# A change to a kernel

A Trainium2 kernel in Tile. Each change is traced through the code before it is run; then its result is given, and at the end why.

## The inputs

From the reference program:

~~~python
D_MODEL = 1024
BATCH = 1
SEQ = 512
DEPTH = 1
N_HEADS = 8
HEAD_DIM = 64
N_KV_HEADS = 2
IDX_HEADS = 8
IDX_DIM = 64
TOPK_MAX = 256
Q_BLOCK = 64
N_BUCKETS = 32
MAX_DISTANCE = 128
D_RNN = D_MODEL
N_RNN_BLOCKS = 8
RNN_BLOCK = D_RNN // N_RNN_BLOCKS
RNN_CONV = 4
LRU_C = 8.0
D_FF = 2816
FFN_CONV = 3
EPS = 1e-6
ATTN_WIDTH = N_HEADS * HEAD_DIM
KV_WIDTH = N_KV_HEADS * HEAD_DIM
SPLITS = (ATTN_WIDTH, KV_WIDTH, KV_WIDTH, IDX_HEADS * IDX_DIM, IDX_DIM, IDX_HEADS, D_RNN, D_RNN, D_MODEL, D_MODEL)
N_IN = 5448
kernel_name = "hybrid_dsa_rglru_convffn_block"
_drawn_inputs = setup_inputs
def setup_inputs(seed: int = 0) -> dict:
    key = jax.random.key(seed)
    ks = jax.random.split(key, 32)
    f32 = jnp.float32
    def nrm(k, shape, scale):
        return jax.random.normal(k, shape, f32) * scale
    L = DEPTH
    a0 = jax.random.uniform(ks[13], (L, D_RNN), f32, 0.9, 0.999)
    p = a0 ** (1.0 / LRU_C)
    lam = jnp.log(p) - jnp.log1p(-p)
    return {
        "x": nrm(ks[0], (BATCH, SEQ, D_MODEL), 1.0),
        "c": nrm(ks[1], (BATCH, D_MODEL), 1.0),
        "w_ada": nrm(ks[2], (L, D_MODEL, 6 * D_MODEL), D_MODEL ** -0.5),
        "b_ada": nrm(ks[3], (L, 6 * D_MODEL), 0.02),
        "g_mix": 1.0 + nrm(ks[4], (L, D_MODEL), 0.02),
        "w_in": nrm(ks[5], (L, D_MODEL, N_IN), D_MODEL ** -0.5),
        "b_in": nrm(ks[6], (L, N_IN), 0.01),
        "rel_bias": nrm(ks[7], (N_BUCKETS, N_HEADS), 0.5),
        "conv_rnn_w": nrm(ks[8], (L, RNN_CONV, D_RNN), RNN_CONV ** -0.5),
        "conv_rnn_b": nrm(ks[9], (L, D_RNN), 0.01),
        "w_rg": nrm(ks[10], (L, N_RNN_BLOCKS, RNN_BLOCK, RNN_BLOCK), RNN_BLOCK ** -0.5),
        "b_rg": nrm(ks[11], (L, D_RNN), 0.01),
        "w_ig": nrm(ks[12], (L, N_RNN_BLOCKS, RNN_BLOCK, RNN_BLOCK), RNN_BLOCK ** -0.5),
        "b_ig": nrm(ks[14], (L, D_RNN), 0.01),
        "lru_lambda": lam,
        "w_o_attn": nrm(ks[15], (L, ATTN_WIDTH, D_MODEL), ATTN_WIDTH ** -0.5),
        "w_o_rnn": nrm(ks[16], (L, D_RNN, D_MODEL), D_RNN ** -0.5),
        "w_out": nrm(ks[17], (L, D_MODEL, D_MODEL), D_MODEL ** -0.5),
        "g_ffn": 1.0 + nrm(ks[18], (L, D_MODEL), 0.02),
        "w_up": nrm(ks[19], (L, D_MODEL, 2 * D_FF), D_MODEL ** -0.5),
        "conv_ffn_w": nrm(ks[20], (L, FFN_CONV, 2 * D_FF), FFN_CONV ** -0.5),
        "conv_ffn_b": nrm(ks[21], (L, 2 * D_FF), 0.01),
        "w_down": nrm(ks[22], (L, D_FF, D_MODEL), D_FF ** -0.5),
        "g_final": 1.0 + nrm(ks[23], (D_MODEL,), 0.02),
    }
def setup_inputs(seed=0):
    import zlib
    import numpy as np
    out = dict(_drawn_inputs(seed))
    spreads = {}
    factors = {'g_mix': 3.336,
     'b_in': 4.363,
     'conv_rnn_b': 5.063,
     'b_rg': 41.531,
     'b_ig': 24.481,
     'g_ffn': 5.802,
     'conv_ffn_b': 25.825,
     'g_final': 8.503}
    for name, (base, spread) in spreads.items():
        noise = np.random.default_rng([zlib.crc32(name.encode()), seed]).standard_normal(out[name].shape)
        drawn = base * np.exp(spread * noise) if base else spread * noise
        out[name] = __import__('jax').numpy.asarray(drawn.astype(out[name].dtype))
    for name, factor in factors.items():
        out[name] = (out[name] * factor).astype(out[name].dtype)
    return out
~~~

## The kernel

This version passes the check below. Parts that the changes do not touch are left out, as marked.

~~~python
import math
from contextlib import ExitStack
import numpy as np
import concourse.bass as bass
import concourse.tile as tile
from concourse import mybir
from concourse._compat import with_exitstack
from concourse.masks import make_identity
F32 = mybir.dt.float32
F32R = mybir.dt.float32r
AF = mybir.ActivationFunctionType
ALU = mybir.AluOpType
D = 1024
S = 512
KT = D // 128
TT = S // 128
D_FF = 2816
FT = D_FF // 128
EPS = 1e-6
NSEL = 128
N_BUCKETS = 32
MAX_DISTANCE = 128
OFF_Q, OFF_K, OFF_V, OFF_QI, OFF_KI, OFF_XR, OFF_YR, OFF_GA, OFF_GB = (
    0, 512, 640, 768, 1280, 1352, 2376, 3400, 4424)
FILL = -3.0e38
TAKEN = -3.4e38
MASKED = -1.0e30
G0 = [("xr", j) for j in range(4)] + [("yr", j) for j in range(3)]
REST = [("yr", 3), ("qi", 0), ("xr", 4), ("qi", 1), ("yr", 4), ("qi", 2), ("xr", 5), ("qi", 3), ("yr", 5), ("kw", 0),
        ("xr", 6), ("k", 0), ("yr", 6), ("v", 0), ("xr", 7), ("q", 0), ("yr", 7), ("q", 1), ("q", 2), ("q", 3)]
REST += [("gb", j) for j in range(8)] + [("ga", j) for j in range(8)]
TILES = G0 + REST
SLOTS = {"W": 3, "w": 6, "t": 75, "b": 8}
SHAPES = {"W": [128, 2048], "w": [128, 1024], "t": [128, 512], "b": [128, 512]}
INFLATE = 1.6
HORIZON = 40.0
EARLY = 3
LAST = 5
ADA0 = 24
ISTEP = {1: 8.0, 2: 36.0, 3: 75.0}
IW = {1: 18.0, 2: 30.0, 3: 45.0}
ASTEP = {0: 62.0, 1: 80.0, 2: 105.0, 3: 145.0}
AW = [8.0, 10.0, 14.0, 17.0]
def tile_columns(kind, j):
    if kind == "q":
        return list(range(OFF_Q + 64 * j, OFF_Q + 64 * j + 64)) + \
            list(range(OFF_Q + 64 * (j + 4), OFF_Q + 64 * (j + 4) + 64))
    if kind == "kw":
        return list(range(OFF_KI, OFF_KI + 72)) + [-1] * 56
    base = {"k": OFF_K, "v": OFF_V, "qi": OFF_QI, "xr": OFF_XR, "yr": OFF_YR,
            "ga": OFF_GA, "gb": OFF_GB}[kind]
    return list(range(base + 128 * j, base + 128 * j + 128))
_COLS = {}
# ... lines 54 to 58 left out
NCOLS = _n
class Buf:
    def __init__(self, kind, shape, dtype, name, reserve=0):
        self.kind, self.shape, self.dtype, self.name, self.reserve = kind, tuple(shape), dtype, name, reserve
        self.real = None
        self.users = []
        self.first = None
        self.left = 0
        self.end = 0.0
    def __getitem__(self, idx):
        return View(self, self.box(idx), ())[idx]
    def box(self, idx=()):
        if not isinstance(idx, tuple):
            idx = (idx,)
        out = []
        for d, n in enumerate(self.shape):
            i = idx[d] if d < len(idx) else slice(None)
            out.append((i, i + 1) if isinstance(i, int) else i.indices(n)[:2])
        return out
    @property
    def all(self):
        return View(self, self.box(), ())
class View:
    def __init__(self, buf, box, ops):
        self.buf, self.bx, self.ops = buf, box, ops
    def _add(self, f):
        return View(self.buf, self.bx, self.ops + (f,))
    def __getitem__(self, idx):
        return self._add(lambda a: a[idx])
    def bitcast(self, dt):
        return self._add(lambda a: a.bitcast(dt))
    def rearrange(self, s, **kw):
        return self._add(lambda a: a.rearrange(s, **kw))
    def ap(self):
        a = self.buf.real
        for f in self.ops:
            a = f(a)
        return a
def vw(a):
    return a.all if isinstance(a, Buf) else a
def real(a):
    if isinstance(a, Buf):
        return a.real
    return a.ap() if isinstance(a, View) else a
def overlap(a, b):
    return all(x[0] < y[1] and y[0] < x[1] for x, y in zip(a, b))
SETS = {"Exp": (0,), "Tanh": (0, 2, 11, 18), "Sigmoid": (2,), "Sqrt": (3,), "Gelu_apprx_tanh": (11,), "Silu": (18,)}
# ... lines 106 to 108 left out
LAT = {"pe": {"pe": 0.0, "act": 0.2, "dve": 0.2, "pool": 0.2, "sp": 0.2},
# ... lines 110 to 113 left out
class Plan:
    def __init__(self):
        self.ops = []
        self.fix = None
        self.soft = None
        self.hor = HORIZON
        self.after = 0.0
    def op(self, engs, reads, writes, emit, func=None, hold=(), n=1, tag="", follow=None):
        o = Op()
        o.engs, o.emit, o.func = engs, emit, func
        o.n, o.tag = n, tag
        o.soft, o.hor, o.after = self.soft, self.hor, self.after
        o.idx, o.fixed, o.succ = len(self.ops), self.fix, []
        deps, bufs = {follow} - {None}, []
        o.weak = set()
        for is_w, vs in ((False, reads), (True, writes)):
            for v in vs:
                if v is None or not isinstance(v, (Buf, View)):
                    continue
                v = vw(v)
                b = v.buf
                for box, w, p in b.users:
                    if (w or is_w) and overlap(box, v.bx):
                        deps.add(p)
        for is_w, vs in ((False, reads), (True, writes)):
            for v in vs:
                if v is None or not isinstance(v, (Buf, View)):
                    continue
                v = vw(v)
                v.buf.users.append((v.bx, is_w, o))
                if v.buf not in bufs:
                    bufs.append(v.buf)
        bufs += hold
        deps.discard(o)
        for b in bufs:
            if b.first is None:
                b.first = o
            elif b.kind in SLOTS and b.first not in deps:
                o.weak.add(b.first)
        deps.discard(o)
        o.weak -= deps
        deps |= o.weak
        o.deps, o.bufs = deps, bufs
        for p in deps:
            p.succ.append(o)
        self.ops.append(o)
        return o
    def order(self):
# ... lines 162 to 197 left out
        def slot_time(o, now):
# ... lines 199 to 204 left out
            for k, (n, r) in need.items():
                q = fifo[k]
                if k in ("W", "w"):
                    if q[0] is not o:
                        return None
                elif r:
                    i = 0
                    while i < r and i < len(q) and q[i] is not o:
# ... lines 213 to 304 left out
def block_kernel(ctx: ExitStack, tc: tile.TileContext, x, cols, wada1, wada2, win0, win, wgate,
                 wo_rnn, wo_attn, w_out, w_up, w_down, rows, rel_bias, onehot, out):
    nc = tc.nc
    const = ctx.enter_context(tc.tile_pool(name="const", bufs=1))
    pools = {"W": ctx.enter_context(tc.tile_pool(name="big", bufs=SLOTS["W"])),
             "w": ctx.enter_context(tc.tile_pool(name="wpool", bufs=SLOTS["w"])),
             "t": ctx.enter_context(tc.tile_pool(name="tp", bufs=SLOTS["t"])),
             "s": ctx.enter_context(tc.tile_pool(name="sm", bufs=24)),
             "b": ctx.enter_context(tc.tile_pool(name="pp", bufs=SLOTS["b"], space=bass.MemoryType.PSUM)),
             "d": ctx.enter_context(tc.tile_pool(name="dr", bufs=1, space=bass.MemoryType.DRAM)),
             "c": const}
    P = Plan()
    uid = [0]
    def buf(kind, shape, dtype, name, reserve=0):
        uid[0] += 1
        return Buf(kind, shape, dtype, f"{name}_{uid[0]}", reserve)
    def t2(dt=F32, shape=(128, 512), name="t"):
        return buf("t", shape, dt, name, 10)
    def bank(reserve=0):
        return buf("b", (128, 512), F32, "ps", reserve)
    def small(shape=(128, 8), name="s"):
        return buf("s", shape, F32, name)
    def cst(shape, name):
        return buf("c", shape, F32, name)
    def alloc(b):
        if b.real is None:
            tag = {"c": b.name, "s": f"s{b.shape[1]}", "d": b.name}.get(b.kind, b.kind)
            b.real = pools[b.kind].tile(list(b.shape), b.dtype, name=b.name, tag=tag)
    def width(v):
        v = vw(v)
        n = 1
        for lo, hi in v.bx[1:]:
            n *= hi - lo
        return n
    def is_ps(v):
        return isinstance(v, (Buf, View)) and vw(v).buf.kind == "b"
    ENG = {"dve": nc.vector, "pool": nc.gpsimd, "act": nc.scalar}
    def dma(dst, src, nbytes, reads=()):
        P.op({"sp": max(0.5, nbytes / 360e3)}, list(reads), [dst],
             lambda e: nc.sync.dma_start(real(dst), src() if callable(src) else src))
    def act(dst, src, func, bias=0.0, scale=1.0, accum=None, hold=()):
        n = width(src)
        cost = 0.04 + 0.00094 * n + 0.093 * sum(isinstance(v, (Buf, View)) for v in (bias, scale, accum))
        kw = {}
        def emit(e):
            if isinstance(bias, (Buf, View)) or bias:
                kw["bias"] = real(bias)
            if isinstance(scale, (Buf, View)) or scale != 1.0:
                kw["scale"] = real(scale)
            if accum is not None:
                kw["accum_out"] = real(accum)
            nc.scalar.activation(real(dst), real(src), func, **kw)
        P.op({"act": cost}, [src, bias, scale], [dst, accum], emit, func=func.name, hold=hold, n=1 + (accum is not None), tag="act")
    def tt(dst, a, b, op, engs=("dve",)):
        n = max(width(a), width(b))
        c = {"dve": 0.07 + 0.00104 * n, "pool": 0.03 + 0.00234 * n}
        P.op({e: c[e] for e in engs}, [a, b], [dst],
             lambda e: ENG[e].tensor_tensor(real(dst), real(a), real(b), op=op), tag="tt")
    def stt(dst, a, s, b, op0, op1):
        n = width(dst)
        P.op({"dve": 0.07 + 0.00116 * n}, [a, s, b], [dst],
             lambda e: nc.vector.scalar_tensor_tensor(real(dst), real(a), real(s), real(b), op0=op0, op1=op1), tag="stt")
    def ts(dst, a, s1, s2, op0, op1=None, engs=("dve",)):
        n = width(dst)
        per = 0.00104 if is_ps(a) else 0.00053
        c = {"dve": 0.07 + per * n + 0.06 * sum(isinstance(v, (Buf, View)) for v in (s1, s2)),
             "pool": 0.05 + 0.0014 * n}
        kw = {} if op1 is None else {"op1": op1}
        P.op({e: c[e] for e in engs}, [a, s1, s2], [dst],
             lambda e: ENG[e].tensor_scalar(real(dst), real(a), real(s1), real(s2), op0=op0, **kw), tag="ts")
    def affine(dst, src, scale, shift):
        n = width(dst)
        def emit(e):
            if e == "act":
                nc.scalar.activation(real(dst), real(src), AF.Identity, bias=real(shift), scale=real(scale))
            else:
                nc.vector.tensor_scalar(real(dst), real(src), real(scale), real(shift), op0=ALU.mult, op1=ALU.add)
        P.op({"act": 0.226 + 0.00094 * n, "dve": 0.19 + 0.00104 * n}, [src, scale, shift], [dst], emit, tag="aff")
    def square(junk, v, accum, engs=("act", "dve")):
        n = width(v)
        c = {"act": 0.133 + 0.00094 * n, "dve": 0.07 + 0.00104 * n}
        def emit(e):
            if e == "act":
                nc.scalar.activation(real(junk), real(v), AF.Square, accum_out=real(accum))
            else:
                nc.vector.scalar_tensor_tensor(real(junk), real(v), 1.0, real(v), op0=ALU.mult, op1=ALU.mult,
                                               accum_out=real(accum))
        P.op({e: c[e] for e in engs}, [v], [junk, accum], emit, n={"act": 2, "dve": 1}, tag="sq")
    def scaled(dst, src, s):
        n = width(src)
        def emit(e):
            if e == "act":
                nc.scalar.activation(real(dst), real(src), AF.Copy, scale=real(s))
            else:
                nc.vector.tensor_scalar(real(dst), real(src), real(s), None, op0=ALU.mult)
        P.op({"act": 0.133 + 0.00094 * n, "dve": 0.13 + 0.00053 * n}, [src, s], [dst], emit, tag="sc")
    def vop(cost, reads, writes, fn, eng="dve", n=1):
        P.op({eng: cost}, reads, writes, lambda e: fn(), n=n, tag="vop")
    def mm(group):
        cost = 0.0
        reads, writes = [], []
        for ps, a, b, st, sp in group:
            n = width(b)
            fp = vw(b).buf.dtype == F32
            cost += max(0.107, 0.00042 * n) if not fp else max(0.214, 0.00168 * n)
            reads += [a, b]
            writes.append(ps)
        def emit(e):
            for ps, a, b, st, sp in group:
                nc.tensor.matmul(real(ps), real(a), real(b), start=st, stop=sp)
        P.op({"pe": cost}, reads, writes, emit, n=sum(1 + (vw(g[2]).buf.dtype == F32) for g in group), tag="mm")
    def mm3(ps, wh, wl, xh, xl, first, last):
        mm([(ps, wh, xh, first, False), (ps, wh, xl, False, False), (ps, wl, xh, False, last)])
    def mm_pair(two):
        group = []
        for k, (a, b) in enumerate(((1, 3), (1, 4), (2, 3))):
            group += [(t[0], t[a], t[b], k == 0, k == 2) for t in two]
        mm(group)
    def transposes(ps, srcs, follow=None):
        def emit(e):
            for i, s in enumerate(srcs):
                nc.tensor.transpose(real(ps[:, i * 128:(i + 1) * 128]), real(s), real(ident))
        return P.op({"pe": 0.109 * len(srcs)}, list(srcs) + [ident], [ps[:, :128 * len(srcs)]], emit, n=len(srcs),
                    tag="tr", follow=follow)
    def split(hi, lo, full, engs=("dve",)):
        act(hi, full, AF.Copy, hold=[vw(lo).buf])
        tt(lo, full, vw(hi).bitcast(F32), ALU.subtract, engs)
    clock = [16.0]
    def planned(us):
        P.fix = clock[0]
        clock[0] += us
    ct = cst((128, NCOLS), "ct")
    def col(name, j=0, n=1):
        o, w = _COLS[name]
        return ct[:, o + j:o + j + n]
    P.soft = -60.0
    dma(ct, cols, 128 * 4 * NCOLS)
    P.soft = None
    ident, ones, mhalf = cst((128, 128), "ident"), cst((128, 128), "ones"), cst((128, 1), "mhalf")
    def mk_ident():
        nc.gpsimd.memset(real(ident), 0.0)
        nc.gpsimd.affine_select(real(ident), real(ident), pattern=[[-1, 128]], compare_op=ALU.not_equal, fill=1.0,
                                base=0, channel_multiplier=1)
    vop(0.5, [], [ident], mk_ident, "pool", 2)
    vop(0.15, [], [ones], lambda: nc.vector.memset(real(ones), 1.0))
    vop(0.05, [], [mhalf], lambda: nc.vector.memset(real(mhalf), -0.5))
    xt = [[t2(name="x") for _ in range(2)] for _ in range(TT)]
    for t in range(TT):
        for h in range(2):
            P.soft = -59.0 + 2 * t + h
            dma(xt[t][h], x[t * 128:(t + 1) * 128, h * 512:(h + 1) * 512], 1 << 18)
    P.soft = 0.0
    csil, crow = cst((128, 8), "csil"), cst((128, 1024), "crow")
    act(csil, col("c", 0, 8), AF.Silu)
    for h in range(2):
        ps = bank()
        for k in range(4):
            dg = t2(shape=(128, 128), name="dg")
            ts(dg, ident, csil[:, 4 * h + k:4 * h + k + 1], None, ALU.mult, engs=("dve", "pool"))
            mm([(ps[:, k * 128:(k + 1) * 128], ones, dg, True, True)])
        act(crow[:, h * 512:(h + 1) * 512], ps, AF.Copy)
    P.soft = None
    def rstd_of(halves):
        parts = [small((128, 1), "ss") for _ in halves]
        ms = small((128, 1), "ms")
        for h, v in enumerate(halves):
            square(t2(name="junk")[:, :width(v)], v, parts[h])
            if h == 0:
                ts(ms, parts[0], 1.0 / D, EPS, ALU.mult, ALU.add)
            else:
                stt(ms, parts[h], 1.0 / D, ms, ALU.mult, ALU.add)
        r = small((128, 1), "rstd")
        vop(0.46, [ms, mhalf], [r],
            lambda: nc.gpsimd.tensor_tensor(real(r), real(ms), real(mhalf), op=ALU.pow), "pool")
        return r
    def normed(halves, after=0.0):
        r = rstd_of(halves)
        o = [t2(name="xs") for _ in range(2)]
        scaled(o[0], halves[0], r)
        P.after = after
        scaled(o[1], halves[1], r)
        P.after = 0.0
        return o
    def dots(dst, raw, e):
        r = raw[:, e, :]
        vop(1.3, [r, crow], [r, dst], lambda: nc.vector.scalar_tensor_tensor(
            real(r), real(r), 1.0, real(crow), op0=ALU.mult, op1=ALU.mult, accum_out=real(dst)))
    sc1p, modc = cst((128, 16), "sc1p"), cst((128, 32), "modc")
    ts(sc1p[:, 0:8], col("b_ada", 8, 8), 1.0, None, ALU.add)
    ts(sc1p[:, 8:16], col("b_ada", 32, 8), 1.0, None, ALU.add)
    def block_of(src, t, kt):
        return src[t][kt // 4][:, (kt % 4) * 128:(kt % 4) * 128 + 128]
    last_tr = [None]
    def modulate(src, kt, scale, shift):
        ps = bank(7)
        last_tr[0] = transposes(ps, [block_of(src, t, kt) for t in range(TT)], last_tr[0])
        full = t2(name="xf")
        act(full, ps, AF.Identity, scale=scale, bias=shift)
        hi, lo = t2(F32R, name="xh"), t2(F32R, name="xl")
        split(hi, lo, full)
        return hi, lo
    xs = [normed(xt[t], 14.0) for t in range(TT)]
    xn = []
    g0ps = [bank() for _ in G0]
    n0 = len(G0) * 128
    for kt in range(KT):
# ... lines 511 to 526 left out
        dots(sc, raw, 1)
        stt(modc[:, 8 + kt:9 + kt], sc, sc1p[:, kt:kt + 1], col("g_mix", kt), ALU.add, ALU.mult)
        dots(sh, raw, 0)
        tt(modc[:, kt:kt + 1], sh, col("b_ada", kt), ALU.add)
# ... lines 531 to 536 left out
        xn.append(modulate(xs, kt, modc[:, 8 + kt:9 + kt], modc[:, kt:kt + 1]))
        for n in range(len(G0)):
            c = slice(n % 4 * 128, n % 4 * 128 + 128)
            planned(0.65)
            mm3(g0ps[n], ws[n // 4][0][:, c], ws[n // 4][1][:, c], xn[kt][0], xn[kt][1], kt == 0, kt == KT - 1)
            P.fix = None
    P.after = 30.0
    sp8 = cst((128, 16), "sp8")
    lam = col("lam", 0, 8)
    u1, s1, s2, q1, mx = (cst((128, 8), n) for n in ("u1", "s1", "s2", "q1", "mx"))
    stt(u1, lam, -1.0, lam, ALU.mult, ALU.max)
    act(u1, u1, AF.Exp, scale=-1.0)
    ts(s1, u1, 2.0, None, ALU.add)
    vop(0.12, [s1], [s1], lambda: nc.vector.reciprocal(real(s1), real(s1)))
    tt(s1, s1, u1, ALU.mult)
    tt(s2, s1, s1, ALU.mult)
    ts(q1, s2, 1.0 / 19.0, None, ALU.mult)
    for n in (17, 15, 13, 11, 9, 7, 5, 3):
        stt(q1, q1, 1.0 / n, s2, ALU.add, ALU.mult)
    stt(q1, q1, 1.0, s1, ALU.add, ALU.mult)
    ts(mx, lam, -1.0, 0.0, ALU.mult, ALU.max)
    stt(mx, q1, 2.0, mx, ALU.mult, ALU.add)
    ts(sp8[:, 0:8], mx, 8.0, None, ALU.mult)
    ts(sp8[:, 8:16], mx, -8.0, None, ALU.mult)
    cbias, cedge, bw = cst((128, 8), "cbias"), cst((128, 24), "cedge"), cst((128, 32), "bw")
    for k in range(4):
        tt(bw[:, 8 * k:8 * k + 8], col("cw", 8 * k, 8), col("b_xr", 0, 8), ALU.mult)
    edge = [cedge.all.rearrange("p (j k) -> p k j", k=3)[:, k, :] for k in range(3)]
    ts(edge[2], bw[:, 0:8], 1.0, None, ALU.mult)
    tt(edge[1], bw[:, 0:8], bw[:, 8:16], ALU.add)
    tt(edge[0], edge[1], bw[:, 16:24], ALU.add)
    tt(cbias, edge[0], bw[:, 24:32], ALU.add)
    tt(cbias, cbias, col("cb", 0, 8), ALU.add)
    P.after = 0.0
    P.soft = 50.0
    graw = buf("W", (128, 8, 256), F32, "graw")
    dma(graw, wgate, 1 << 20)
    wg = []
    for a in range(4):
        hi, lo = t2(F32R, (128, 2, 256), "wgh"), t2(F32R, (128, 2, 256), "wgl")
        split(hi, lo, graw[:, 2 * a:2 * a + 2, :])
        wg.append((hi, lo))
    P.soft = None
    byname = {e: (e[0], e[1], win, n // 2, n % 2, KT) for n, e in enumerate(REST)}
    order = [byname[e] for e in REST if e[0] not in ("ga", "gb")]
    order += [byname["gb", j] for j in range(8)] + [byname["ga", j] for j in range(8)]
    order += [("wr", j, wo_rnn, j // 2, j % 2, KT) for j in range(8)]
    order += [("wa", j, wo_attn, j // 2, j % 2, 4) for j in range(8)]
    raws = {}
    def wtile(src, c, sub, nk):
        key = (id(src), c)
        if key not in raws:
            raws[key] = buf("W", (128, nk, 256), F32, "wr")
            dma(raws[key], src[c], 128 * nk * 256 * 4)
        hi, lo = buf("w", (128, nk, 128), F32R, "wh"), buf("w", (128, nk, 128), F32R, "wl")
        split(hi, lo, raws[key][:, :, sub * 128:(sub + 1) * 128])
        return hi, lo
    def proj(hi, lo, rhs, nk):
        ps = bank()
        for k in range(nk):
            planned(0.65)
            mm3(ps, hi[:, k, :], lo[:, k, :], rhs[k][0], rhs[k][1], k == 0, k == nk - 1)
            P.fix = None
        return ps
    bidx = {t: n for n, t in enumerate(TILES)}
    def bcol(kind, j):
        return col("b_in", bidx[kind, j])
    def evac_full(ps, kind, j):
        f = t2(name=kind)
        act(f, ps, AF.Identity, bias=bcol(kind, j))
        return f
    def evac_split(ps, kind, j):
        hi, lo = t2(F32R, name=kind + "h"), t2(F32R, name=kind + "l")
        act(hi, ps, AF.Identity, bias=bcol(kind, j))
        stt(lo, ps, bcol(kind, j), vw(hi).bitcast(F32), ALU.add, ALU.subtract)
        return hi, lo
    R = {}
    def rnn_x(j, ps):
        P.soft = clock[0] + 10.0
        xc = t2(name="xc")
        act(xc, ps, AF.Identity, scale=col("cw", 24 + j), bias=cbias[:, j:j + 1])
        for k in (2, 1, 0):
            s = 3 - k
            stt(xc[:, s:], ps[:, :S - s], col("cw", 8 * k + j), xc[:, s:], ALU.mult, ALU.add)
        tt(xc[:, 0:3], xc[:, 0:3], cedge[:, 3 * j:3 * j + 3], ALU.subtract)
        R[j] = xc
    yg = {}
    rnn = [None] * 8
    def take_y(j, ps):
        P.soft = clock[0] + 10.0
        yg[j] = evac_full(ps, "yr", j)
    def rnn_batch(js):
        base = clock[0] + 2.0
        def at(us):
            P.soft, P.hor = base + us, 1.0
        g = {}
        at(0.0)
        for j in js:
            xc = R[j]
            hi, lo = t2(F32R, name="xch"), t2(F32R, name="xcl")
            split(hi, lo, xc)
            whi, wlo = wg[j // 2]
            for e, b in ((0, "b_rg"), (1, "b_ig")):
                p = bank(2)
                c = slice(e * 128, (e + 1) * 128)
                mm3(p, whi[:, j % 2, c], wlo[:, j % 2, c], hi, lo, True, True)
                g[j, e] = t2(name="rg")
                act(g[j, e], p, AF.Sigmoid, bias=col(b, j))
            clock[0] += 1.3
        am = {}
        for j in js:
            at(5.0)
            r, u, xc = g[j, 0], g[j, 1], R[j]
            tt(u, u, xc, ALU.mult, ("dve", "pool"))
            t, a, m = t2(name="t"), t2(name="a"), t2(name="m")
            act(t, r, AF.Tanh, scale=sp8[:, j:j + 1])
            at(7.0)
            act(a, r, AF.Exp, scale=sp8[:, 8 + j:9 + j])
            tt(m, a, a, ALU.mult, ("dve", "pool"))
            stt(m, m, 1.0, t, ALU.add, ALU.mult)
            am[j] = (a, m)
        for j in js:
            a, m = am[j]
            u = g[j, 1]
            at(11.0)
            act(m, m, AF.Sqrt)
            tt(u, u, m, ALU.mult, ("dve", "pool"))
            h = t2(name="h")
            vop(0.61, [a, u], [h], lambda h=h, a=a, u=u: nc.vector.tensor_tensor_scan(
                real(h), real(a), real(u), 0.0, op0=ALU.mult, op1=ALU.add))
            y = yg[j]
            at(14.0)
            act(y, y, AF.Gelu_apprx_tanh)
            tt(y, y, h, ALU.mult, ("dve", "pool"))
            P.soft, P.hor = None, 20.0
            hi, lo = t2(F32R, name="rh"), t2(F32R, name="rl")
            split(hi, lo, y)
            rnn[j] = (hi, lo)
        P.soft, P.hor = None, HORIZON
    got = {}
    def idx_scores(i, wi):
        W = 128 * (i + 1)
        acc = t2(name="sc")
        kh, kl = got["kw", 0]
        c = slice(i * 128, (i + 1) * 128)
        for j in range(4):
            qh, ql = got["qi", j]
            pair = [(bank(2), slice(64 * e, 64 * e + 64)) for e in range(2)]
            mm_pair([(ps[:, :W], qh[r, c], ql[r, c], kh[r, :W], kl[r, :W]) for ps, r in pair])
            for e in range(2):
                h, ps = 2 * j + e, pair[e][0]
                rl = t2(name="rl")
                act(rl[:, :W], ps[:, :W], AF.Relu, scale=0.125)
                w = wi[:, 8 * i + h:8 * i + h + 1]
                if h == 0:
                    ts(acc[:, :W], rl[:, :W], w, None, ALU.mult)
                else:
                    stt(acc[:, :W], rl[:, :W], w, acc[:, :W], ALU.mult, ALU.add)
        d = acc[:, W - 128:W]
        vop(0.3, [d], [d], lambda: nc.gpsimd.affine_select(
            real(d), real(d), pattern=[[-1, 128]], compare_op=ALU.is_ge, fill=FILL, base=0, channel_multiplier=1), "pool")
        return acc
    def topk(i, acc):
        W = 128 * (i + 1)
        a = acc[:, :W]
        s0 = P.soft + 4.0
        for n in range(NSEL // 8):
            P.soft = s0 + IW[i] * n / 16
            m8 = small(name="m8")
            vop(0.07 + 0.00104 * W, [a], [m8], lambda m8=m8: nc.vector.max(real(m8), real(a)))
            vop(0.07 + 0.00104 * W, [a, m8], [a], lambda m8=m8: nc.vector.match_replace(real(a), real(m8), real(a), TAKEN))
        ts(a, a, -3.3e38, MASKED, ALU.is_gt, ALU.mult)
        return acc
    bt = []
    def bias_tables():
        rb = cst((128, 128), "rb")
        vop(0.15, [], [rb], lambda: nc.gpsimd.memset(real(rb), 0.0), "pool")
        dma(rb[:32, :8], rel_bias, 1024)
        scratch = buf("d", (8, 640), F32, "scratch")
        spread = buf("d", (128, 8 * 640), F32, "spread")
        for o, n in ((0, 512), (512, 128)):
            oh, g = t2(name="oh"), t2(name="g")
            dma(oh[:, :n], onehot[:, o:o + n], 128 * 4 * n)
            ps = bank()
            mm([(ps[:, :n], rb, oh[:, :n], True, True)])
            ts(g[:, :n], ps[:, :n], 8.0, None, ALU.mult)
            dma(scratch[:, o:o + n], lambda g=g, n=n: real(g[:8, :n]), 8 * 4 * n, [g[:8, :n]])
        dma(spread, lambda: real(scratch).rearrange("h u -> (h u)").unsqueeze(0).to_broadcast([128, 8 * 640]),
            128 * 640 * 32, [scratch])
        for h in range(0, 8, 2):
            b = t2(shape=(128, 2, 256), name="bt")
            def src(h=h):
                s0 = real(spread)[0:1, :]
                return bass.AP(tensor=s0.tensor, offset=s0.offset + 640 * h + 127 + 256,
                               ap=[[8 * 640 - 1, 128], [640, 2], [1, 256]])
            dma(b, src, 1 << 18, [spread])
            bt.extend([b[:, 0, :], b[:, 1, :]])
    def attn_probs(i, mask, g):
        W = 128 * (i + 1)
        out = []
        kh, kl = got["k", 0]
        c = slice(i * 128, (i + 1) * 128)
        s0 = P.soft
        for h in range(4 * g, 4 * g + 4):
            P.soft, P.hor = s0 + AW[i] * (h % 4) / 5.0, 5.0
            bm = t2(name="bm")
            near = min(W, 256)
            if W > near:
                ts(bm[:, :W - near], mask[:, :W - near], bt[h][:, 0:1], 1.0, ALU.add, ALU.mult, ("pool", "dve"))
            tt(bm[:, W - near:W], bt[h][:, 256 - near:], mask[:, W - near:W], ALU.add, ("pool",))
            r = slice(64 * (h // 4), 64 * (h // 4) + 64)
            qh, ql = got["q", h % 4]
            ps = bank(2)
            mm3(ps[:, :W], qh[r, c], ql[r, c], kh[r, :W], kl[r, :W], True, True)
            l = t2(name="l")
            nmax, sums = small((128, 1), "nmax"), small((128, 1), "sums")
            lw = l[:, :W]
            vop(0.07 + 0.00104 * W, [ps[:, :W], bm[:, :W]], [lw, nmax],
                lambda lw=lw, ps=ps, bm=bm, nmax=nmax: nc.vector.tensor_tensor_reduce(
                    real(lw), real(ps[:, :W]), real(bm[:, :W]), 0.125, -3.0e38, ALU.add, ALU.max, real(nmax)), n=2)
            ts(nmax, nmax, -1.0, None, ALU.mult)
            act(lw, lw, AF.Exp, bias=nmax, accum=sums)
            vop(0.07, [sums], [sums], lambda sums=sums: nc.vector.reciprocal(real(sums), real(sums)))
            act(lw, lw, AF.Copy, scale=sums)
            out.append(l)
        return out
    attn = []
    def attn_out(i, Pr, g):
        if not attn:
            for j in range(4):
                attn.append((t2(F32R, name="ah"), t2(F32R, name="al")))
        po = bank(3)
        vh, vl = got["vt"]
        for kb in range(i + 1):
            c = slice(kb * 128, (kb + 1) * 128)
            pt = bank(2)
            transposes(pt, [Pr[a][:, c] for a in range(4)])
            hi, lo = t2(F32R, name="pth"), t2(F32R, name="ptl")
            act(hi, pt, AF.Copy)
            tt(lo, pt, vw(hi).bitcast(F32), ALU.subtract)
            mm3(po, vh[:, c], vl[:, c], hi, lo, kb == 0, kb == i)
        r = slice(64 * g, 64 * g + 64)
        c = slice(i * 128, (i + 1) * 128)
        for a in range(4):
            hi, lo = attn[a]
            s = slice(a * 128, (a + 1) * 128)
            act(hi[r, c], po[r, s], AF.Copy)
            tt(lo[r, c], po[r, s], hi[r, c].bitcast(F32), ALU.subtract)
    ga_b = [[None, None], [None, None]]
    mid = []
    merged = []
    def consume(kind, j, ps):
        P.soft = clock[0] + 12.0
        take(kind, j, ps)
        P.soft = None
    def take(kind, j, ps):
        if kind == "xr":
            rnn_x(j, ps)
        elif kind == "yr":
            take_y(j, ps)
        elif kind in ("q", "qi", "k"):
            got[kind, j] = evac_split(ps, kind, j)
        elif kind == "kw":
            f = evac_full(ps, "kw", 0)
            hi, lo = t2(F32R, name="kih"), t2(F32R, name="kil")
            for b in range(2):
                r = slice(64 * b, 64 * b + 64)
                act(hi[r], f[0:64], AF.Copy)
                stt(lo[r], ps[0:64], bcol("kw", 0)[0:64], hi[0:64].bitcast(F32), ALU.add, ALU.subtract)
            got["kw", 0] = (hi, lo)
            wt = cst((128, 32), "wtok")
            p = bank(2)
            transposes(p, [f[:, t * 128:(t + 1) * 128] for t in range(TT)])
            ts(wt.all.rearrange("p (t h) -> p t h", h=8),
               p.all.rearrange("p (t c) -> p t c", c=128)[:, :, 64:72], float(np.float32(8 ** -0.5)), None, ALU.mult)
            got["wi"] = wt
        elif kind == "v":
            f = evac_full(ps, "v", 0)
            p = bank(2)
            transposes(p, [f[:, t * 128:(t + 1) * 128] for t in range(TT)])
            hi, lo = t2(F32R, name="vh"), t2(F32R, name="vl")
            act(hi, p, AF.Copy)
            tt(lo, p, vw(hi).bitcast(F32), ALU.subtract)
            got["vt"] = (hi, lo)
        elif kind in ("gb", "ga"):
            got[kind, j] = evac_full(ps, kind, j)
        elif kind == "wr":
            s = got["gb", j]
            tt(s, ps, s, ALU.mult)
            mid.append(s)
        elif kind == "wa":
            s = got["ga", j]
            tt(s, ps, s, ALU.mult)
            tt(s, s, mid[j], ALU.add, ("dve", "pool"))
            hi, lo = t2(F32R, name="mh"), t2(F32R, name="ml")
            split(hi, lo, s)
            merged.append((hi, lo))
    gcols = [cst((128, 8), "g1c"), cst((128, 8), "g2c")]
    def ada_rest(n):
        sec, q = n // 4, n % 4
        P.soft = clock[0] + 25.0
        raw = buf("W", (128, 2, 1024), F32, "wa")
        dma(raw, wada2[n], 1 << 20)
        for e in range(2):
            kt = 2 * q + e
            d = small((128, 1), "md")
            dots(d, raw, e)
            if sec in (0, 3):
                tt(gcols[sec // 3][:, kt:kt + 1], d, col("b_ada", 16 + kt + 24 * (sec // 3)), ALU.add)
            elif sec == 1:
                tt(modc[:, 16 + kt:17 + kt], d, col("b_ada", 24 + kt), ALU.add)
            else:
                stt(modc[:, 24 + kt:25 + kt], d, sc1p[:, 8 + kt:9 + kt], col("g_ffn", kt), ALU.add, ALU.mult)
        if sec in (0, 3) and q == 3:
            ps, g = bank(2), t2(shape=(128, 128), name="gt")
            P.op({"pe": 0.109}, [gcols[sec // 3], ident], [ps[:8, :128]],
                 lambda e: nc.tensor.transpose(real(ps[:8, :128]), real(gcols[sec // 3]), real(ident)), tag="tr")
            act(g[:8, :], ps[:8, :128], AF.Copy)
            line = buf("d", (8, 128), F32, "gline")
            dma(line, lambda: real(g[:8, :]), 4096, [g[:8, :]])
            for h in range(2):
                ga_b[sec // 3][h] = t2(name="ga")
                dma(ga_b[sec // 3][h], lambda h=h: real(line)[4 * h:4 * h + 4, :].rearrange("k p -> (k p)").unsqueeze(
                    0).to_broadcast([128, 512]), 1 << 18, [line])
        P.soft = None
    for n, (kind, j) in enumerate(G0):
        consume(kind, j, g0ps[n])
    ada_next = 0
    t0 = [0.0]
    masks = {}
    for i, (kind, j, src, c, sub, nk) in enumerate(order):
        if (kind, j) == ("qi", 0):
            bias_tables()
        hi, lo = wtile(src, c, sub, nk)
        rhs = {"wr": rnn, "wa": attn}.get(kind, xn)
        ps = proj(hi, lo, rhs, nk)
        consume(kind, j, ps)
        if (kind, j) == ("yr", 3):
            rnn_batch(range(0, 4))
        if (kind, j) == ("yr", 7):
            rnn_batch(range(4, 8))
        if (kind, j) == ("ga", 7):
            P.soft, P.hor = clock[0] + 1.0, 1.0
            for n in range(8):
                for e in ("gb", "ga"):
                    act(got[e, n], got[e, n], AF.Sigmoid)
            P.soft, P.hor = None, HORIZON
        if kind in ("gb", "ga"):
            clock[0] += 2.9
        if (kind, j) == ("kw", 0):
            t0[0] = clock[0]
            for t in (1, 2, 3):
                P.soft, P.hor = t0[0] + ISTEP[t], 20.0
                acc = idx_scores(t, got["wi"])
                masks[t] = topk(t, acc)
            P.soft, P.hor = None, HORIZON
        if (kind, j) == ("q", 3):
            masks[0] = t2(name="mask")
            def mk(m=masks[0]):
                nc.gpsimd.memset(real(m), 0.0)
                nc.gpsimd.affine_select(real(m[:, :128]), real(m[:, :128]), pattern=[[-1, 128]],
                                        compare_op=ALU.is_ge, fill=MASKED, base=0, channel_multiplier=1)
# ... lines 899 to 920 left out
    for t in range(TT):
        hv = []
        c = slice(t * 128, (t + 1) * 128)
        for h in range(2):
            xr_ = t2(name="xr_")
            dma(xr_, x[t * 128:(t + 1) * 128, h * 512:(h + 1) * 512], 1 << 18)
            ps = bank()
            for k in range(KT):
                planned(0.65)
                mm3(ps, merged[k][0][:, c], merged[k][1][:, c], wo[k, h][0], wo[k, h][1], k == 0, k == KT - 1)
                P.fix = None
            tt(xr_, ps, xr_, ALU.add)
# ... lines 933 to 935 left out
        for h in range(2):
            ps = bank()
            transposes(ps, [xs2[h][:, k * 128:(k + 1) * 128] for k in range(4)])
            for k in range(4):
# ... lines 940 to 942 left out
                affine(full, ps[:, k * 128:(k + 1) * 128], modc[:, 24 + kt:25 + kt], modc[:, 16 + kt:17 + kt])
                act(hi[:, c], full, AF.Copy)
                tt(lo[:, c], full, hi[:, c].bitcast(F32), ALU.subtract)
    acts = []
    half = {}
    early = []
    for n in range(EARLY):
        early.append((bank(), *wtile(w_up, n // 2, n % 2, KT)))
    for c in (slice(0, 256), slice(256, 512)):
        for ps, whi, wlo in early:
            for k in range(KT):
                planned(0.325)
                mm3(ps[:, c], whi[:, k, :], wlo[:, k, :], xn2[k][0][:, c], xn2[k][1][:, c], k == 0, k == KT - 1)
                P.fix = None
    for n in range(2 * FT):
# ... lines 958 to 966 left out
        a = t2(name="cv")
        act(a, ps, AF.Identity, scale=col("fw", 88 + n), bias=col("fb", n))
        for k in (1, 0):
            s = 2 - k
            stt(a[:, s:], ps[:, :S - s], col("fw", 44 * k + n), a[:, s:], ALU.mult, ALU.add)
        half[e] = a
        if e == 1:
# ... lines 974 to 982 left out
    for f in range(FT):
        if f % 2 == 0:
            draw = buf("W", (128, 2, 1024), F32, "wd")
            dma(draw, w_down[f // 2], 1 << 20)
        pair = []
        for h in range(2):
            r = draw[:, f % 2, h * 512:(h + 1) * 512]
            tt(r, r, ga_b[1][h], ALU.mult)
            hi, lo = t2(F32R, name="dh"), t2(F32R, name="dl")
            split(hi, lo, r)
            pair.append((hi, lo))
        dsplit.append(pair)
    for h in range(2):
        dma(gfin[h], rows[0:1, h * 512:(h + 1) * 512].to_broadcast([128, 512]), 1 << 18)
    dps = [[bank(2) for _ in range(2)] for _ in range(TT)]
    def down(ps, t, h, f, n, first, last):
        c = slice(t * 128, (t + 1) * 128)
        hi, lo = dsplit[f][h]
        planned(0.00127 * (n.stop - n.start))
        mm3(ps[:, n], acts[f][0][:, c], acts[f][1][:, c], hi[:, n], lo[:, n], f == first, f == last)
        P.fix = None
    full = slice(0, 512)
    tail = FT - LAST
    for f in range(FT - LAST):
# ... lines 1007 to 1011 left out
    for t in range(TT):
        parts, outs = [], []
        for h in range(2):
            cut = (t, h) == (TT - 1, 1)
            for n in [slice(0, 256), slice(256, 512)] if cut else [full]:
                ps = bank() if cut else dps[t][h]
                for f in range(tail, FT):
                    down(ps, t, h, f, n, tail if cut else 0, FT - 1)
# ... lines 1020 to 1043 left out
def _bucket(n):
    n = np.maximum(n, 0)
    max_exact = N_BUCKETS // 2
    nf = np.maximum(n, 1).astype(np.float32)
    large = max_exact + (np.log(nf / np.float32(max_exact)) / np.float32(math.log(MAX_DISTANCE / max_exact))
                         * np.float32(N_BUCKETS - max_exact)).astype(np.int32)
    large = np.minimum(large, N_BUCKETS - 1)
    return np.where(n < max_exact, n, large)
def _onehot():
    b = _bucket(511 - np.arange(640))
    m = np.zeros((128, 640), np.float32)
    m[b, np.arange(640)] = 1.0
    return m
def _colmajor(v):
    return np.ascontiguousarray(v.reshape(-1, 128).T)
def _pack_cols(w, cols):
    K = w.shape[0]
    c = np.asarray(cols)
    m = np.zeros((K, len(c)), w.dtype)
    ok = c >= 0
    m[:, ok] = w[:, c[ok]]
    return m
def _chunk(m, width):
    K, N = m.shape
    return np.ascontiguousarray(m.reshape(K // 128, 128, N // width, width).transpose(2, 1, 0, 3))
# ... lines 1069 to 1101 left out
_ORDER = ["x", "cols", "wada1", "wada2", "win0", "win", "wgate", "wo_rnn", "wo_attn", "w_out", "w_up", "w_down",
          "rows", "rel_bias", "onehot"]
def kernel(**inputs):
    import concourse.bacc as _bacc
    from concourse.bass_utils import run_bass_kernel_spmd as _run
    lay = _layout({k: np.asarray(v) for k, v in inputs.items()})
    nc = _bacc.Bacc("TRN2", target_bir_lowering=False, num_devices=1)
    arrays, args = {}, []
    for name in _ORDER:
        a = lay[name]
        arrays[f"in_{name}_dram"] = a
        args.append(nc.dram_tensor(f"in_{name}_dram", a.shape, mybir.dt.from_np(a.dtype), kind="ExternalInput").ap())
    o = nc.dram_tensor("out_0_dram", (S, D), F32, kind="ExternalOutput").ap()
# ... lines 1115 to 1119 left out
~~~

## The check

Each version is built for the chip and then run in the instruction-level simulator with its race detector on. The run must end, and the outputs must be finite and agree with the reference within bounds. A version can fail by a data race, a semaphore race, a deadlock, NaN or inf, wrong values, a read of memory that it has not written, or a refusal by the build. The simulator fills memory that was never written with NaN and refuses most reads of bytes that still belong to an earlier tile. Tile gives a tile its slot at its first write; tiles of one tag take their slots in the order in which the code first writes them, while other ready work may be reordered; a deadlock over slots is found when the kernel is built. The race detector takes semaphore waits and drains, with what follows from them, as order. Queue order serves between TensorE's matmuls and transposes, except in the row-tile case below; on another engine it does not order a compute instruction's write after an earlier compute instruction's read, whatever the distance. It also counts as data races, when nothing orders them, two engines on one PSUM bank and 32-partition quadrant, reads included; two matmuls from different row tiles of one tiling mode into one bank and quadrant; and two Pool instructions in which different Q7 cores both read or both write the same 16 partitions, the cores being counted from each operand's start partition. A wait on an engine's compute instruction covers its earlier compute instructions. Most reads of SBUF or PSUM bytes last written under another tensor's name are refused, padding included.

## Change 1, to the kernel above

~~~diff
--- before.py
+++ after.py
@@ -415,11 +415,8 @@
         P.op({"pe": cost}, reads, writes, emit, n=sum(1 + (vw(g[2]).buf.dtype == F32) for g in group), tag="mm")
     def mm3(ps, wh, wl, xh, xl, first, last):
         mm([(ps, wh, xh, first, False), (ps, wh, xl, False, False), (ps, wl, xh, False, last)])
-    def mm_pair(two):
-        group = []
-        for k, (a, b) in enumerate(((1, 3), (1, 4), (2, 3))):
-            group += [(t[0], t[a], t[b], k == 0, k == 2) for t in two]
-        mm(group)
+    def mm2(ps, w, xh, xl):
+        mm([(ps, w, xh, True, False), (ps, w, xl, False, True)])
     def transposes(ps, srcs, follow=None):
         def emit(e):
             for i, s in enumerate(srcs):
@@ -605,10 +602,21 @@
         f = t2(name=kind)
         act(f, ps, AF.Identity, bias=bcol(kind, j))
         return f
-    def evac_split(ps, kind, j):
+    HALF = (slice(0, 64), slice(64, 128))
+    def evac_stack(ps, kind, j):
+        out = []
+        for e in range(2):
+            a, b = HALF[e], HALF[1 - e]
+            v = t2(F32R, name=kind)
+            act(v[a], ps[a], AF.Identity, bias=bcol(kind, j)[a])
+            stt(v[b], ps[a], bcol(kind, j)[a], v[a].bitcast(F32), ALU.add, ALU.subtract)
+            out.append(v)
+        return out
+    def evac_twice(ps, kind, r):
         hi, lo = t2(F32R, name=kind + "h"), t2(F32R, name=kind + "l")
-        act(hi, ps, AF.Identity, bias=bcol(kind, j))
-        stt(lo, ps, bcol(kind, j), vw(hi).bitcast(F32), ALU.add, ALU.subtract)
+        for b in HALF:
+            act(hi[b], ps[r], AF.Identity, bias=bcol(kind, 0)[r])
+            stt(lo[b], ps[r], bcol(kind, 0)[r], hi[b].bitcast(F32), ALU.add, ALU.subtract)
         return hi, lo
     R = {}
     def rnn_x(j, ps):
@@ -680,11 +688,9 @@
         kh, kl = got["kw", 0]
         c = slice(i * 128, (i + 1) * 128)
         for j in range(4):
-            qh, ql = got["qi", j]
-            pair = [(bank(2), slice(64 * e, 64 * e + 64)) for e in range(2)]
-            mm_pair([(ps[:, :W], qh[r, c], ql[r, c], kh[r, :W], kl[r, :W]) for ps, r in pair])
             for e in range(2):
-                h, ps = 2 * j + e, pair[e][0]
+                h, ps = 2 * j + e, bank(2)
+                mm2(ps[:, :W], got["qi", j][e][:, c], kh[:, :W], kl[:, :W])
                 rl = t2(name="rl")
                 act(rl[:, :W], ps[:, :W], AF.Relu, scale=0.125)
                 w = wi[:, 8 * i + h:8 * i + h + 1]
@@ -734,7 +740,7 @@
     def attn_probs(i, mask, g):
         W = 128 * (i + 1)
         out = []
-        kh, kl = got["k", 0]
+        kh, kl = got["k", 0][g]
         c = slice(i * 128, (i + 1) * 128)
         s0 = P.soft
         for h in range(4 * g, 4 * g + 4):
@@ -744,10 +750,8 @@
             if W > near:
                 ts(bm[:, :W - near], mask[:, :W - near], bt[h][:, 0:1], 1.0, ALU.add, ALU.mult, ("pool", "dve"))
             tt(bm[:, W - near:W], bt[h][:, 256 - near:], mask[:, W - near:W], ALU.add, ("pool",))
-            r = slice(64 * (h // 4), 64 * (h // 4) + 64)
-            qh, ql = got["q", h % 4]
             ps = bank(2)
-            mm3(ps[:, :W], qh[r, c], ql[r, c], kh[r, :W], kl[r, :W], True, True)
+            mm2(ps[:, :W], got["q", h % 4][g][:, c], kh[:, :W], kl[:, :W])
             l = t2(name="l")
             nmax, sums = small((128, 1), "nmax"), small((128, 1), "sums")
             lw = l[:, :W]
@@ -794,16 +798,13 @@
             rnn_x(j, ps)
         elif kind == "yr":
             take_y(j, ps)
-        elif kind in ("q", "qi", "k"):
-            got[kind, j] = evac_split(ps, kind, j)
+        elif kind in ("q", "qi"):
+            got[kind, j] = evac_stack(ps, kind, j)
+        elif kind == "k":
+            got["k", 0] = [evac_twice(ps, "k", r) for r in HALF]
         elif kind == "kw":
             f = evac_full(ps, "kw", 0)
-            hi, lo = t2(F32R, name="kih"), t2(F32R, name="kil")
-            for b in range(2):
-                r = slice(64 * b, 64 * b + 64)
-                act(hi[r], f[0:64], AF.Copy)
-                stt(lo[r], ps[0:64], bcol("kw", 0)[0:64], hi[0:64].bitcast(F32), ALU.add, ALU.subtract)
-            got["kw", 0] = (hi, lo)
+            got["kw", 0] = evac_twice(ps, "kw", HALF[0])
             wt = cst((128, 32), "wtok")
             p = bank(2)
             transposes(p, [f[:, t * 128:(t + 1) * 128] for t in range(TT)])
~~~

### Trace

1. The hunks, in order.
- `mm_pair` goes and `mm2(ps, w, xh, xl)` comes: two matmuls into one bank, start on the first, stop on the second.
- `evac_split` becomes `evac_stack` (two "t" tiles per projection, hi in one 64-partition half, lo in the other) and `evac_twice` (hi and lo tiles, one source half copied to both halves). Both read the projection bank `ps` from ScalarE and VectorE.
- `idx_scores`: one `bank(2)` per head, with a K=128 `mm2` on `got["qi", j][e]` and the kw tiles.
- `attn_probs`: `got["k", 0][g]` picks the key pair; `mm2` uses `got["q", h % 4][g]`.
- `take`: q and qi go to `evac_stack`, k to two `evac_twice` calls, kw to one. k now holds 4 "t" tiles instead of 2.

2. Arithmetic of `mm2`. For e=0, `v[0:64]` = hi and `v[64:128]` = lo of the head on `ps[0:64]`. For e=1, `v[64:128]` = hi and `v[0:64]` = lo of the head on `ps[64:128]`. `kh` holds the same 64 key rows in both halves, and so does `kl`. Contracting over 128 partitions gives (qh+ql)·kh, then (qh+ql)·kl accumulates on it. That is the three old terms plus ql·kl. Because the key halves are identical, the swapped order for e=1 changes nothing.

3. Head mapping. For qi, tile j covers columns OFF_QI+128j onward, so half e is head 2j+e, matching `h = 2 * j + e`. For j=0 that is heads 0 and 1, for j=2 heads 4 and 5, for j=3 heads 6 and 7. For q, `tile_columns` puts head j on rows 0:64 and head j+4 on 64:128. With g=0, h=0..3 takes `[0]`; with g=1, h=7 takes `got["q", 3][1]`, which is head 7. The old `r` was 64·(h//4) = 64g, so the half is the same. `got["k", 0][g]` comes from `HALF[g]`, KV head g, with bias `bcol("k", 0)[r]`. For kw, rows 0:64 are the index key; `wi` still comes from `f`. Shapes: lhsT [128,128], rhs [128,W], with W = 256, 384, 512 for index tiles and 128..512 for attention, each within one bank.

4. Are all bytes written before they are read? In `evac_stack`, `act` writes `v[a]` over 512 columns, `stt` reads `v[a]` and writes `v[b]`. Both halves are written under the tile's own name before `mm2` reads `[:, c]`. In `evac_twice`, `act` writes `hi[b]` before `stt` reads it, for b = 0:64 and then 64:128, so both tiles end up full. In `Plan`, the box comes from the first index on a `Buf`: `v[a]`, `ps[a]`, and `v[:, c]` spanning all partitions, so `mm2` depends on both writers. `bcol(...)[a]` keeps the column's box. No unwritten read appears.

5. Operand partitions of the new `act`. In `evac_stack`, input `ps[a]`, bias `[a]` and output `v[a]` share a start. In `evac_twice`, with b ≠ r, input and bias start at r and the output at b. Each operand takes its partitions from its own dim 0, and starts 0 and 64 are quadrant boundaries. The old kw code had an output at 64 from an input at 0; the new part is a PSUM source with a bias, both aligned to each other. Whether a builder check exists for this, the Trainium skill does not say.

6. Operand partitions of the new `stt`. In `evac_stack`: in0 `ps[a]` (PSUM), scalar `bcol[a]` (SBUF), in1 `v[a]` (SBUF). Both SBUF inputs start at a; only the output moves to b. One tensor input is in PSUM, which is allowed.
In `evac_twice`: `stt(lo[b], ps[r], bcol(kind, 0)[r], hi[b].bitcast(F32), ...)`. The trips:
- kw, r=0:64, b=0:64: scalar at 0, in1 at 0.
- kw, r=0:64, b=64:128: scalar at 0, in1 at 64.
- k, r=0:64: the same two trips.
- k, r=64:128, b=0:64: scalar at 64, in1 at 0.
- k, r=64:128, b=64:128: both at 64.
Is a differing start allowed? The Trainium skill, "VectorE: DVE Perf Modes", states that the compiler back end compares the start partitions of the SBUF inputs of `scalar_tensor_tensor`, pointer scalar included, and refuses with NCC_IBIR297 when they differ. It exempts only a pointer scalar lying in PSUM. Here the scalar is a view of `ct`, from the SBUF `const` pool, and `hi` is an SBUF "t" tile. The removed kw loop read `hi[0:64]` with `bcol("kw", 0)[0:64]` on both trips, which kept the starts equal; the new code reads `hi[b]`. Three instructions now have SBUF inputs at partitions 0 and 64, and they meet the refusal condition.

7. PSUM bank sharing. In `evac_stack`, e=1's `act` reads `ps[64:128]` (quadrants 2, 3) while e=0's `stt` reads `ps[0:64]` (quadrants 0, 1): different quadrants. In `evac_twice`, the second `act` reads `ps[r]` and the first `stt` reads `ps[r]`, in the same quadrants, with no data dependency between them. `evac_full` for kw also reads that bank on ScalarE. All are accesses to one tile `ps`, and Tile serializes same-bank accesses of two engines within a tensor, so semaphore waits order them. `Plan` sets the emission order and, for some ops, the engine; it adds no waits.

8. TensorE. The removed `mm_pair` alternated row tiles at 0 and 64 into separate banks. `mm2` uses the full 128 rows, so no row-tile pairing remains. Each bank gets one group with start=True first, then one accumulate, in queue order. The removed code carried no explicit waits; Tile generates them from the accesses.

9. Slots. "t" has 75 slots and k holds two more live tiles until the last `attn_probs`. q, qi and kw keep 2 each. In `idx_scores` each op needs one fresh bank, not two, which eases tag "b". In `evac_twice`, `lo` is first written by `stt` after `hi`. Pool sizes are unchanged, so the space total does not move. The slot planning in `order` and `slot_time` is partly left out, so a slot deadlock cannot be traced from the printed lines.

10. Weighing. The arithmetic, head mapping, first writes and bank accesses all close. The mismatch in step 6 is in the instruction itself and holds on every schedule: kw's second trip, k's r=0:64 second trip and k's r=64:128 first trip. It is met when the kernel is built for the chip, before any simulation. A slot deadlock from the two extra tiles is only possible and ranks below it. The forecast is a refusal by the build at the `stt` in `evac_twice`, for SBUF inputs starting at different partitions.

Verdict before the run: the build refuses it (chance of passing: 14 in 100).

### Result

The version passed the check.

## Why change 1 passed

A near version read memory that it had not written, or went out of bounds:

~~~text
RuntimeError: Attempt to read data for sbuf tensor kh_420_1353 (id: 289) accessed memory that's potentially conflicting with
  - rg_211_826 (line 332, id: 208)
~~~

From that version to this one:

~~~diff
--- before.py
+++ after.py
@@ -617,5 +617,5 @@
         for b in HALF:
             act(hi[b], ps[r], AF.Identity, bias=bcol(kind, 0)[r])
-            stt(lo[b], ps[r], bcol(kind, 0)[r], hi[r].bitcast(F32), ALU.add, ALU.subtract)
+            stt(lo[b], ps[r], bcol(kind, 0)[r], hi[b].bitcast(F32), ALU.add, ALU.subtract)
         return hi, lo
     R = {}
~~~

The riskiest place is the `stt` in `evac_twice`, which reads `hi` while the loop `for b in HALF` is still filling it. With `hi[b].bitcast(F32)` it reads the half that `act(hi[b], ps[r], ...)` has just written on the same trip, so every byte read is already written under the tile's name.

The near version read `hi[r]`. For kw and for k with r=0:64, the first trip has b=r, so that read is covered. For k with r=64:128, the first trip has b=0:64: only `hi[0:64]` is written, and the `stt` reads `hi[64:128]`, whose bytes still belong to the slot's earlier tile. The message names `kh_420_1353` against `rg_211_826`; `kh` is `kind + "h"` for k, and `rg` is a "t" tile of `rnn_batch`. The message does not say which k pair, but by the code only the r=64:128 one reads a half of `hi` before it is written. The rule comes from the check's statement and the message: most reads of bytes last written under another tensor's name are refused.

The Trainium skill, "VectorE: DVE Perf Modes", says the compiler back end refuses a `scalar_tensor_tensor` whose SBUF inputs, pointer scalar included, start on different partitions. Three instructions here have that form, yet this build accepted them; whether this build runs that back-end check is not printed. Their behaviour on a chip is not shown.

The trace in hindsight. Step 10 went wrong, by what it drew from step 6: "Three instructions now have SBUF inputs at partitions 0 and 64, and they meet the refusal condition." The count of three is right and the page is reported correctly. The unchecked assumption was that this kernel's build applies that verifier check; step 10 then treated it as certain: "It is met when the kernel is built for the chip". Nothing printed shows whether this build makes that check for these instructions; no step asked. So this cause is only likely. Nothing printed before the run ruled the refusal out, but the pass shows that this build did not make it, and 14 percent was too low.

Step 4 closed the real risk correctly: "`act` writes `hi[b]` before `stt` reads it". The possible slot deadlock of step 9 did not occur.

To carry over. When a loop fills a tile half by half, check on every trip that the half read by the next instruction is one already written, including the case where the source half is the upper one. Do not treat a forecast back-end refusal such as NCC_IBIR297 as certain; here a `scalar_tensor_tensor` with SBUF scalar and SBUF tensor starting at 0 and 64 was accepted.
